# A change to a kernel

A Trainium2 kernel in raw Bass. Each change is traced through the code before it is run; then its result is given, and at the end why.

## The inputs

From the reference program:

~~~python
D_MODEL = 1024
BATCH = 1
SEQ = 256
DEPTH = 1
HEAD_DIM = 64
SWA_Q_HEADS = 8
SWA_KV_HEADS = 2
SWA_GROUP = SWA_Q_HEADS // SWA_KV_HEADS
WINDOW = 128
FOX_HEADS = 4
MLA_HEADS = 4
MLA_Q_RANK = 256
MLA_KV_RANK = 128
MLA_NOPE_DIM = 64
MLA_ROPE_DIM = 32
MLA_V_DIM = 64
ROPE_THETA = 10000.0
REL_BUCKETS = 32
REL_MAX_DIST = 128
D_FF = 2816
CONV_WIDTH = 3
Q_BLOCK = 128
EPS = 1e-6
NEG_INF = -1e30
SWA_WIDTH = SWA_Q_HEADS * HEAD_DIM
FOX_WIDTH = FOX_HEADS * HEAD_DIM
MLA_WIDTH = MLA_HEADS * MLA_V_DIM
MIX_WIDTH = SWA_WIDTH + FOX_WIDTH + MLA_WIDTH
SWA_COLS = (SWA_Q_HEADS + 2 * SWA_KV_HEADS) * HEAD_DIM
FOX_COLS = 3 * FOX_HEADS * HEAD_DIM + FOX_HEADS
MLA_COLS = MLA_Q_RANK + MLA_KV_RANK + MLA_ROPE_DIM
IN_COLS = SWA_COLS + FOX_COLS + MLA_COLS
MLA_QK_DIM = MLA_NOPE_DIM + MLA_ROPE_DIM
GLA_HEADS = 4
GLA_DK = 64
GLA_DV = 128
GLA_KEY_W = GLA_HEADS * GLA_DK
GLA_VAL_W = GLA_HEADS * GLA_DV
GLA_GATE_RANK = 16
GLA_GATE_NORMALIZER = 16.0
GLA_CHUNK = 64
def setup_inputs(seed=0):
    out = dict(first_inputs(seed))
    for name, value in second_inputs(seed + 1).items():
        if name != "x":
            out[name + "_2"] = value
    return out
def setup_inputs(seed=0):
    import zlib
    import numpy as np
    out = dict(_drawn_inputs(seed))
    spreads = {}
    factors = {'swa_sinks': 3.383,
     'b_alpha_2': 4.084,
     'gla_norm_g_2': 3.243,
     'pool_scale_2': 3.422,
     'b_router_group_2': 17.685,
     'b_router_expert_2': 27.131,
     'norm2_g_2': 2.881}
    for name, (base, spread) in spreads.items():
        noise = np.random.default_rng([zlib.crc32(name.encode()), seed]).standard_normal(out[name].shape)
        drawn = base * np.exp(spread * noise) if base else spread * noise
        out[name] = __import__('jax').numpy.asarray(drawn.astype(out[name].dtype))
    for name, factor in factors.items():
        out[name] = (out[name] * factor).astype(out[name].dtype)
    return out
~~~

## The kernel

This version passes the check below. Parts that the changes do not touch are left out, as marked.

~~~python
import math
from contextlib import ExitStack
import numpy as np
import concourse.bass as bass
from concourse import mybir
from concourse.alu_op_type import AluOpType as ALU
P = 128
S = 256
TT = S // P
D = 1024
KD = D // P
HD = 64
SWA_HEADS, SWA_KV, FOX_HEADS, MLA_HEADS = 8, 2, 4, 4
# ... lines 14 to 22 left out
FF_CHUNKS = D_FF // FF_CHUNK
FF_TILES = D_FF // P
LATE = FF_CHUNKS - 3
EPS = 1e-6
# ... lines 27 to 36 left out
SLOTS = S * TOP_K
# ... lines 38 to 40 left out
MORE = S // CH - 1
# ... lines 42 to 49 stand in the diff
DEEP, EARLY, SPARE = 22, 6, 2
UNIT = 2048
TAIL = KV_RANK + ROPE + FOX_HEADS
FOX_K = HD + 33
SWA_ORDER = [0, 4, 1, 5, 2, 6, 3, 7]
U_PROJ = 0
U_WOUT = U_PROJ + 8
U_FFN = U_WOUT + 4
U_GLA = U_FFN + 3 * FF_CHUNKS
# ... lines 59 to 63 left out
LEFT = D // 2
# ... lines 65 to 68 left out
        self.at, self.size = {}, 0
    def add(self, name, n):
        self.at[name] = (self.size, self.size + n)
# ... lines 72 to 86 left out
RC = Columns()
# ... lines 88 to 90 left out
SC = Columns()
for _n, _w in (("uq", 2 * MLA_HEADS * MLA_QK), ("ukv", MLA_HEADS * (NOPE + HD)), ("w_alpha", GLA_KEY),
               ("pool_w", POOL_G * P), ("a_low", KD * GLA_RANK), ("router", KD * (GROUPS + EXPERTS)),
               ("router_b", GROUPS + EXPERTS)):
    SC.add(_n, _w)
# ... lines 96 to 102 stand in the diff
    def __init__(self, engine, sem):
        self.engine, self.sem, self.n, self.extra = engine, sem, 0, 0
    def mark(self, instruction):
        instruction.then_inc(self.sem, 1)
# ... lines 107 to 112 left out
def build(nc, x_in, units_in, const_in, vec_in, rows_in, small_in, bias_in, out):
# ... lines 114 to 116 left out
    MUL, ADD, SUB, MAX, MIN, EQ, GT = ALU.mult, ALU.add, ALU.subtract, ALU.max, ALU.min, ALU.is_equal, ALU.is_gt
    ds = bass.ds
    mm = nc.tensor.matmul
    ctx = ExitStack()
    with ctx:
        def sb(name, shape, dt=fp32):
            return ctx.enter_context(nc.sbuf_tensor(name, shape, dt))
# ... lines 124 to 129 stand in the diff
        RWH, RWL = (sb(f"rank_w_{part}", [P, KD * GLA_RANK], f32r) for part in ("high", "low"))
        sb("early_spare", [P, UNIT - 2 * KD * GLA_RANK - CC["ones"].start])
        const = sb("const", [P, CC.size])
        vec = sb("vec", [P, VC.size])
        KEPT = RC["final"].start
        with nc.sbuf_tensor("rows", [P, KEPT], fp32) as rows:
            pass
        third_low = sb("third_low", [P, UNIT], f32r)
        with nc.sbuf_tensor("small_units", [P, 2, UNIT], fp32) as small_units:
# ... lines 139 to 151 stand in the diff
        with nc.sbuf_tensor("features_unit", [P, UNIT], fp32) as features_unit:
            pass
        sb("features_kept", [P, KD * S - 2 * KD * CH])
        junk = sb("junk", [P, D])
        ms = sb("ms", [P, len(NORM_PARTS), 8])
        rstd = sb("rstd", [P, len(NORM_PARTS), 8])
        mse = ms
        neghalf = sb("neghalf", [P, 8])
        IN_ARENA = DEEP - RING - EARLY - 3
        FFN_FLOAT32, EXPERTS_FLOAT32 = 6144, 7084
        ARENA = EXPERTS_FLOAT32 + TT * D + IN_ARENA * UNIT
# ... lines 163 to 165 left out
        psum = ctx.enter_context(nc.psum_tensor("psum", [P, 8, 512], fp32))
        with nc.sbuf_tensor("arena", [P, ARENA], fp32) as arena:
            pass
        with ExitStack() as space:
            def parts_tensor(name, shape):
                return [space.enter_context(nc.sbuf_tensor(f"{name}_{part}", [P, *shape], f32r))
                        for part in ("high", "low")]
            space.enter_context(nc.sbuf_tensor("ffn_float32", [P, FFN_FLOAT32], fp32))
            HTH, HTL = parts_tensor("ht", (KD, S))
            AFH, AFL = parts_tensor("af", (2, 2, S))
            FWH, FWL = parts_tensor("ffn_w", (2, UNIT))
        with ExitStack() as space:
# ... lines 178 to 183 stand in the diff
            def tile(self, *dims):
                n = math.prod(dims)
                v = self.space[:, self.at:self.at + n]
                self.at += n
                assert self.at <= self.space.shape[1], self.at
                if len(dims) == 1:
                    return v
                names = "abcd"[:len(dims)]
                return v.rearrange(f"p ({' '.join(names)}) -> p {' '.join(names)}",
                                   **{k: d for k, d in zip(names[1:], dims[1:])})
        def c_(name):
            return const[:, CC[name]]
        def v_(name, i):
            a = VC[name].start + i
            return vec[:, a:a + 1]
        def r_(name):
            return rows[:, RC[name]]
        def s_(name):
            return small[:, SC[name]]
        ident, ones, tri, stri, btri = c_("ident"), c_("ones"), c_("tri"), c_("stri"), c_("btri")
# ... lines 204 to 214 stand in the diff
        rot = A.tile(4, TT, (MLA_HEADS + 1) * HALF)
        FE = A.tile(TT, P)
# ... lines 217 to 228 stand in the diff
        AF = A.tile(2, 2, S)
        T2 = A.tile(TT, D)
# ... lines 231 to 236 left out
        A = Arena(arena[:, 0:FFN_FLOAT32])
        AL = A.tile(S)
        at = A.at
# ... lines 240 to 245 left out
        at = A.at
        QZ = A.tile(2, TT, 2, P)
        T1a, T1b = (arena[:, at + n * 2 * S:at + (n + 1) * 2 * S].rearrange("p (a b) -> p a b", a=2) for n in range(2))
        at = A.at
        PB = A.tile(POOL_G, PAD + S)
        YP = arena[:, at:at + POOL_G * S].rearrange("p (a b) -> p a b", a=POOL_G)
        A = Arena(arena[:, parts_end + 2 * 4 * S + 4 * UNIT:ARENA])
        SP = A.space[:, 0:KD * S].rearrange("p (a b) -> p a b", a=KD)
        V, ST = A.tile(TT, GLA_VAL), A.tile(TT, GLA_HEADS, P)
        A = Arena(ht_space)
        RS = A.space[:, 0:4 * S].rearrange("p (a b) -> p a b", a=4)
        SS, KET = A.tile(3, 2, S), A.tile(TT, GLA_KEY)
        A = Arena(hn_space)
# ... lines 259 to 261 left out
        A = Arena(rows_space)
        UP = A.tile(POOL_G, PAD + S)
        YPH, YPL = (third_low[:, n * 4 * S:(n + 1) * 4 * S].rearrange("p (a b) -> p a b", a=4) for n in range(2))
        A = Arena(arena[:, parts_end:parts_end + 2 * 4 * S])
        PA = A.tile(POOL_G, PAD + S)
        OTH, OTL = (v.rearrange("p a b c -> p (a b) c") for v in (AFH[:, :, :, :], AFL[:, :, :, :]))
        A = Arena()
# ... lines 269 to 282 left out
        with nc.sbuf_tensor("tables_ahead", [P, A.at], fp32):
# ... lines 284 to 286 left out
            with nc.sbuf_tensor("sums_kept", [P, 2 * D_EXP], fp32):
                with nc.sbuf_tensor("token_onehot", [P, 2, S], f32r) as W:
# ... lines 289 to 292 left out
        LIST = A.tile(3, TASKS)
# ... lines 294 to 297 left out
        A = Arena(ring[:, 5, :])
        MC, MS, MB, onesrow, PASS_OF, EXPERT_OF = (A.tile(NJ) for _ in range(6))
        MORE_TW, XWT = A.tile((MORE + 1) * 2 * EXPERTS), XW[:, 0]
        x_loaded, const_loaded, vec_loaded, rows_loaded, small_loaded = map(
            sem, ("x_loaded", "const_loaded", "vec_loaded", "rows_loaded", "small_loaded"))
        ident_loaded, second_loaded = sem("ident_loaded"), sem("second_loaded")
        unit_loaded = [sem(f"unit_loaded{i}") for i in range(RING)]
        kept_loaded = [sem(f"kept_loaded{i}") for i in range(6)]
        spare_loaded = [sem(f"spare_loaded{i}") for i in range(SPARE)]
        unit_used = sem("unit_used")
# ... lines 308 to 314 stand in the diff
            sem, ("lat_hn", "lat_tr", "lat_ct", "lat_up", "q_split", "qk_rot", "qk_tr", "qmt_sb", "kmt_sb"))
        fz_ready, flog_ready, flf_ready, ft_sb, fq_sb, fk_sb, fox_pads = map(
            sem, ("fz_ready", "flog_ready", "flf_ready", "ft_sb", "fq_sb", "fk_sb", "fox_pads"))
        group_tr, gt_dve, gt_act = map(sem, ("group_tr", "gt_dve", "gt_act"))
        s_done, s_read, mx_ready, exp_done, pt_done, pt_sb, pv_done, o_sb = map(
            sem, ("s_done", "s_read", "mx_ready", "exp_done", "pt_done", "pt_sb", "pv_done", "o_sb"))
        hi_ready, lo_ready, ht_hi, ht_lo, af_parts = map(sem, ("hi_ready", "lo_ready", "ht_hi", "ht_lo", "af_parts"))
# ... lines 322 to 346 left out
        last_down, last_hi, last_lo = sem("last_down"), sem("last_hi"), sem("last_lo")
# ... lines 348 to 353 stand in the diff
        slot_loaded = list(unit_loaded)
        loaded_ahead = [len(range(k, U_EXP, RING)) for k in range(RING)]
# ... lines 356 to 365 left out
        def unit(engine, n, i=0):
            if n < U_EXP:
                engine.wait_ge(unit_loaded[n % RING], 16 * (n // RING + 1) + 16 * i)
                return ring[:, n % RING, :]
            at = expert_slots[(n - U_EXP) % DEEP]
            engine.wait_ge(slot_loaded[at], 16 * (loaded_ahead[at] + (n - U_EXP) // DEEP + 1) + 16 * i)
            return slots[at]
        def splits(n):
            return n - U_FFN + 1
        def gate_of(e):
# ... lines 376 to 381 stand in the diff
            return n - 1 if n >= U_FFN + 2 else None
# ... lines 383 to 387 left out
        def split_lo(dve, n, i=0):
            dve.wait_ge(hi_ready, i * RING + splits(n))
            h, l = parts_slot(n)
            nc.vector.tensor_tensor(l, ring[:, n % RING, :], h.bitcast(fp32), SUB).then_inc(lo_ready, 1)
# ... lines 392 to 472 left out
        def _(pe):
            busy_with = HT[:, :, :].rearrange("p a b -> p (a b)")
            def stay_busy(count, bank=0, data=busy_with, n=512):
                for _ in range(count):
                    mm(psum[:, bank, 0:n], ident, data[:, 0:n], start=True, stop=True)
# ... lines 478 to 503 stand in the diff
                    if first and half == 0 and k % 2 == 0:
# ... lines 505 to 585 left out
            def group_transposes(k, bank, half=0):
                for tt in range(TT):
                    at = half * S + tt * P
                    last = nc.tensor.transpose(psum[:, bank, at:at + P], HN[:, tt, k * P:(k + 1) * P], ident)
                last.then_inc(group_tr, 1)
# ... lines 591 to 599 stand in the diff
# ... lines 600 to 685 left out
# ... lines 686 to 692 stand in the diff
# ... lines 693 to 695 left out
# ... lines 696 to 704 stand in the diff
# ... lines 705 to 716 left out
            out_quarter(0, w, 3).then_inc(unit_used, 1)
# ... lines 718 to 724 stand in the diff
# ... lines 725 to 732 left out
            out_quarter(1, w, 3).then_inc(unit_used, 1)
# ... lines 734 to 774 stand in the diff
                    for half in range(2):
# ... lines 776 to 783 left out
            def ffn_down(c, n0, i=0, ready=None, first=False, final=False):
# ... lines 785 to 789 left out
                for kk, tt, n in BY_BANKS if final else [(kk, tt, n) for kk, tt in BY_ROWS for n in range(2)]:
                    a = kk * D + n * 512
# ... lines 792 to 798 stand in the diff
# ... lines 799 to 1103 left out
        def _(act):
            step = Chain(act, act_steps)
            def mean_squares(event, parts, ready=None, dump=junk):
                assert len(parts) <= NORM_PARTS[event]
                at = D
                for n, part in enumerate(parts):
                    if ready is not None:
                        act.wait_ge(x_ready, ready + n)
                    if event == 0:
                        act.wait_ge((x_loaded, second_loaded)[n], 16)
                    size = part.free_size()
                    if at + size > D:
                        if event + n > 0:
                            act.wait_ge(squares_summed, parts_before(event) + n)
                        at = 0
# ... lines 1119 to 1158 stand in the diff
                if half == 1:
                    last.then_inc(hi_ready, 1)
            def take_transposes(stage, gain):
                for b in (1, 3):
# ... lines 1163 to 1165 left out
                    else:
                        for k in range(2):
                            last = nc.scalar.activation(HT[:, 2 * b + k, :], psum[:, b, k * S:(k + 1) * S], ACT.Copy,
                                                        scale=v_(gain, 2 * b + k))
                    last.then_inc(ht_act, 1)
# ... lines 1171 to 1177 stand in the diff
                act.wait_ge(mx_ready, s + 1)
# ... lines 1179 to 1190 left out
            def group_scale(event):
# ... lines 1192 to 1200 stand in the diff
            exps(0)
# ... lines 1202 to 1237 left out
            for tt in range(TT):
                last = copy(KMT[0:MLA_QK, :, tt * P:(tt + 1) * P],
# ... lines 1240 to 1248 stand in the diff
            act.wait_ge(fox_pads, 1)
# ... lines 1250 to 1252 left out
            for s in range(8, HEADS):
# ... lines 1254 to 1256 left out
                if s + 2 < HEADS:
# ... lines 1258 to 1269 stand in the diff
                for at, k in enumerate(K_ORDER):
                    b = k // 2
                    if k % 2 == 0:
                        act.wait_ge(tr_done, 4 * (stage - (stage >= 2)) + b + 1)
                    else:
# ... lines 1275 to 1281 stand in the diff
            def ffn(c, i=0):
                split_hi(act, U_FFN + 2 + 3 * c, i)
                act.wait_ge(unit_used, i * 6 + (U_FFN + 1 + 3 * c if c else U_FFN + 2))
# ... lines 1285 to 1329 left out
            act.wait_ge(unit_used, U_LATE + 5)
# ... lines 1331 to 1338 stand in the diff
            copy(AL[0:GLA_RANK, :], psum[0:GLA_RANK, 3, 0:S]).then_inc(al_sb, 1)
# ... lines 1340 to 1388 left out
            for j in range(4):
                act.wait_ge(merged, j + 1)
                copy(HTH[:, 2 * j:2 * j + 2, :], HT[:, 2 * j:2 * j + 2, :]).then_inc(merged_hi, 1)
                if j == 1:
                    split_hi(act, U_WOUT2)
# ... lines 1394 to 1402 stand in the diff
            for tt in range(TT):
                act.wait_ge(rstd_ready, roots_before(10) + tt + 1)
# ... lines 1405 to 1506 left out
        def _(pool):
            nc.gpsimd.memset(neghalf[:, :], -0.5).then_inc(pool_steps, 1)
            pool.wait_ge(pool_steps, 1)
            steps = 1
            def inverse_roots(event):
                n = NORM_PARTS[event] // roots_of(event)
                for k in range(roots_of(event)):
# ... lines 1514 to 1521 stand in the diff
# ... lines 1522 to 1527 left out
            with pool.Fori(0, FF_CHUNKS // 2) as i:
# ... lines 1529 to 1535 stand in the diff
            for n, (dst, src, g) in enumerate(((PA, UP, 0), (PB, PA, 1), (PA, PB, 2), (PB, PA, 3))):
# ... lines 1537 to 1549 left out
        def _(dve):
            step = Chain(dve, dve_steps)
            V_ = nc.vector
            tt_op, ts_op, stt = V_.tensor_tensor, V_.tensor_scalar, V_.scalar_tensor_tensor
            def add_eps(event):
                n = NORM_PARTS[event] // roots_of(event)
                for a in range(0, NORM_PARTS[event], n):
                    dve.wait_ge(squares_summed, parts_before(event) + a + n)
                    ts_op(mse[:, event, a:a + n], ms[:, event, a:a + n], EPS, None, ADD).then_inc(eps_added, 1)
            def roots_ready(event, n=None):
                dve.wait_ge(rstd_ready, roots_before(event) + (n or roots_of(event)))
# ... lines 1561 to 1569 stand in the diff
                    if gain is None:
                        last = V_.tensor_copy(HT[:, 2 * b:2 * b + 2, :], proj_bank(b))
                    else:
                        for k in range(2):
# ... lines 1574 to 1617 stand in the diff
                b = SM[:, s % NS, :]
                if s >= NS:
                    dve.wait_ge(pt_done, s - NS + 1)
# ... lines 1621 to 1640 left out
            def group_scale(event):
                add_eps(event)
# ... lines 1643 to 1650 stand in the diff
# ... lines 1651 to 1717 left out
            for tt in range(TT):
                last = V_.tensor_copy(QMT[0:MLA_QK, :, tt * P:(tt + 1) * P],
# ... lines 1720 to 1742 stand in the diff
                    stt(HTL[:, k, :], psum[:, 4 + k // 2, (k % 2) * S:(k % 2 + 1) * S], v_(gain, k),
                        HTH[:, k, :].bitcast(fp32), MUL, SUB).then_inc(ht_lo, 1)
# ... lines 1745 to 1792 left out
# ... lines 1793 to 1800 stand in the diff
# ... lines 1801 to 1906 left out
# ... lines 1907 to 1915 stand in the diff
            tt_op(X[:, 1, LEFT:], X[:, 1, LEFT:], psum[:, 7, :], ADD).then_inc(x_ready, 1)
# ... lines 1917 to 2189 left out
    mixed = np.concatenate([*(np.arange(h * HD, (h + 1) * HD) for h in SWA_ORDER), np.arange(a_width + F, D),
                            np.arange(a_width, a_width + F)])
# ... lines 2192 to 2197 left out
    q, k, v, r, low, pool, gg, gp = np.split(w, np.cumsum(widths)[:-1], axis=1)
# ... lines 2199 to 2204 left out
    pairs = np.concatenate([eg, eu], axis=2)
    halves = pairs.reshape(EXPERTS, 2, HALF_K, P, 2 * D_EXP).transpose(1, 0, 3, 2, 4).reshape(2, EXPERTS, P, UNIT)
# ... lines 2207 to 2210 left out
    for name, src in (("attn_pre", "attn_pre_norm"), ("group", "group_norm"), ("ffn_pre", "ffn_pre_norm"),
                      ("norm1", "norm1_g_2"), ("norm2", "norm2_g_2"), ("q_lat", "q_latent_norm"),
                      ("kv_lat", "kv_latent_norm"), ("pool_scale", "pool_scale_2"), ("gla", "gla_norm_g_2"),
                      ("conv", "conv_w"), ("conv_b", "conv_b")):
# ... lines 2215 to 2241 left out
~~~

## The check

Each version is built for the chip and then run in the instruction-level simulator with its race detector on. The run must end, and the outputs must be finite and agree with the reference within bounds. A version can fail by a data race, a semaphore race, a deadlock, NaN or inf, wrong values, a read of memory that it has not written, or a refusal by the build. The simulator fills memory that was never written with NaN and refuses most reads of bytes that still belong to an earlier tile.

## Change 1, to the kernel above

~~~diff
--- before.py
+++ after.py
@@ -42,8 +42,9 @@
 TASKS = SLOTS // CH
 D_EXP = 256
 HALF_K = KD // 2
-NORM_PARTS = (2, 4, 2, 2, 2, 2, 2, 2, 2, 8, 2, 1, 1)
+NORM_PARTS = (2, 4, 2, 2, 2, 4, 4, 4, 4, 8, 2, 1, 1)
 WHOLE = (2, 3, 4)
+BORDERS = (5, 6, 7, 8)
 FINAL = 11
 GROUP_SPANS = {2: slice(0, 512), 3: slice(512, 768), 4: slice(768, 1024)}
 RING = 6
@@ -96,7 +97,7 @@
 def parts_before(event):
     return sum(NORM_PARTS[:event])
 def roots_of(event):
-    return 2 if NORM_PARTS[event] == 2 and event not in WHOLE else 1
+    return 2 if event in BORDERS or NORM_PARTS[event] == 2 and event not in WHOLE else 1
 def roots_before(event):
     return sum(roots_of(e) for e in range(event))
 class Chain:
@@ -124,6 +125,8 @@
         def sem(name):
             return ctx.enter_context(nc.semaphore(name))
         ring = sb("ring", [P, RING, UNIT])
+        with nc.sbuf_tensor("first_odd", [P, 2, UNIT], f32r) as first_odd:
+            pass
         spare_units = sb("spare_units", [P, SPARE, UNIT])
         with nc.sbuf_tensor("early_unit", [P, UNIT], fp32) as early_unit:
             pass
@@ -139,13 +142,14 @@
             pass
         sb("rows_kept", [P, KEPT - UNIT])
         assert RC["ffn_post"].stop == UNIT
-        sb("small_spare", [P, 3 * UNIT - KEPT - SC["a_low"].stop])
+        small_spare = sb("small_spare", [P, 3 * UNIT - KEPT - SC["a_low"].stop])
         small = sb("small", [P, SC.size])
         X = sb("X", [P, TT, D])
         final_row = X[:, 0, :]
         with nc.sbuf_tensor("HN", [P, TT, D], fp32) as HN:
             pass
         third_high = sb("third_high", [P, UNIT], f32r)
+        DIAG = HN[:, 0, 0:TT * P].rearrange("p (a b) -> p a b", a=TT)
         with nc.sbuf_tensor("HT", [P, KD, S], fp32) as HT:
             pass
         XW = sb("xw", [P, 2, KD, CH])
@@ -178,6 +182,14 @@
             space.enter_context(nc.sbuf_tensor("experts_float32", [P, EXPERTS_FLOAT32], fp32))
             YH = space.enter_context(nc.sbuf_tensor("weighted", [P, 2, D], f32r))
             more_units = space.enter_context(nc.sbuf_tensor("more_units", [P, IN_ARENA, UNIT], fp32))
+        MIX_AT, TOKENS_AT = 6216, 17032
+        with ExitStack() as space:
+            space.enter_context(nc.sbuf_tensor("heads_float32", [P, MIX_AT], fp32))
+            MIXH, MIXL = parts_tensor("mixed", (KD, S))
+            space.enter_context(nc.sbuf_tensor("heads_float32_too", [P, TOKENS_AT - MIX_AT - 2 * KD * S], fp32))
+            first_even_high = space.enter_context(nc.sbuf_tensor("first_even_high", [P, UNIT], f32r))
+            space.enter_context(nc.sbuf_tensor("after_high", [P, ARENA - TOKENS_AT - 2 * UNIT], fp32))
+            first_even_low = space.enter_context(nc.sbuf_tensor("first_even_low", [P, UNIT], f32r))
         class Arena:
             def __init__(self, space=None):
                 self.at, self.space = 0, arena if space is None else space
@@ -204,11 +216,13 @@
         causal, iota = c_("causal"), c_("iota")
         A = Arena()
         bias = A.tile(SWA_HEADS, P + S)
+        QF, KF, VF = A.tile(FOX_HEADS, S), A.tile(FOX_HEADS, S), A.tile(TT, 256)
+        assert A.at <= MIX_AT
         QA, KA, VA = A.tile(4, S), A.tile(S), A.tile(TT, P)
-        QF, KF, VF = A.tile(FOX_HEADS, S), A.tile(FOX_HEADS, S), A.tile(TT, 256)
         CQ, CK = A.tile(TT, Q_RANK), A.tile(TT, 164)
         CQT, CKT = A.tile(2, S), A.tile(S)
         QM, KM = A.tile(TT, MLA_HEADS, MLA_QK), A.tile(TT, MLA_HEADS, MLA_QK)
+        assert A.at >= MIX_AT + 2 * KD * S
         VM = A.tile(TT, MLA_HEADS, HD)
         QMT, KMT = A.tile(MLA_HEADS, S), A.tile(MLA_HEADS, S)
         QR = A.tile(TT, MLA_HEADS + 1, ROPE)
@@ -217,12 +231,11 @@
         FT = FE.rearrange("p a b -> p (a b)")
         fz, fabs, fexp, flog = (A.tile(TT, FOX_HEADS) for _ in range(4))
         NS = 3
-        SM = A.tile(NS, P + S + 2)
+        SM = Arena(small_spare).tile(NS, P + S + 2)
         PT = A.tile(2, 3, P)
         O = A.tile(TT, D)
         nmax, psums, rsum = A.tile(HEADS, 2), A.tile(HEADS, 2), A.tile(HEADS, 2)
-        assert A.at <= ARENA - KD * S
-        MIXT = arena[:, ARENA - KD * S:ARENA].rearrange("p (a b) -> p a b", a=KD)
+        assert A.at <= TOKENS_AT
         A = Arena()
         U = A.tile(2, 4, S)
         G = A.tile(2, 2, S)
@@ -308,7 +321,7 @@
         squares_summed, eps_added, rstd_ready = map(sem, ("squares_summed", "eps_added", "rstd_ready"))
         hn_dve, hn_act, tr_done, ht_dve, ht_act = map(sem, ("hn_dve", "hn_act", "tr_done", "ht_dve", "ht_act"))
         x_ready, y_done, t2_ready = sem("x_ready"), sem("y_done"), sem("t2_ready")
-        half_done, half_squares = sem("half_done"), sem("half_squares")
+        half_done = sem("half_done")
         bias_loaded = sem("bias_loaded")
         evac_dve, evac_act = sem("evac_dve"), sem("evac_act")
         lat_hn, lat_tr, lat_ct, lat_up, q_split, qk_rot, qk_tr, qmt_sb, kmt_sb = map(
@@ -348,6 +361,7 @@
         more_done, more_back, last_rows, out_first, out_second, out_stored = map(
             sem, ("more_done", "more_back", "last_rows", "out_first", "out_second", "out_stored"))
         up_conv, pool_zero = sem("up_conv"), sem("pool_zero")
+        first_parts = sem("first_parts")
         dve_steps, act_steps, pool_steps = sem("dve_steps"), sem("act_steps"), sem("pool_steps")
         block = ctx.enter_context(nc.Block())
         slots = [ring[:, k, :] for k in range(RING)]
@@ -376,6 +390,10 @@
             return U_EXP if e == 0 else U_EXP - 1 + 3 * e
         def down_of(e):
             return UNITS - 1 if e == EXPERTS - 1 else U_EXP + 4 + 3 * e
+        BY_POOL = [*range(U_WOUT, U_FFN)]
+        FIRST_PIECES = 4
+        def first_slot(n):
+            return (first_odd[:, 0, :], first_odd[:, 1, :]) if n % 2 else (first_even_high[:, :], first_even_low[:, :])
         def parts_slot(n):
             return FWH[:, n % 2, :], FWL[:, n % 2, :]
         def slot_free_at(n):
@@ -478,26 +496,35 @@
             def transposes(stage):
                 for tt in range(TT):
                     if stage == 4:
-                        pe.wait_ge(x_ready, 7 + tt)
+                        pe.wait_ge(x_ready, 9 + tt)
                         late = 2 if tt == 1 else None
                     else:
                         late = None
                         pe.wait_ge(hn_dve, (2 * stage + 2 if stage else 1) + tt)
-                        if tt == 1:
-                            pe.wait_ge(hn_act, stage + 3 if stage else 1)
-                    src = X if stage == 4 else HN
                     for b in range(KD // 2):
                         if b == late:
-                            pe.wait_ge(x_ready, 9)
+                            pe.wait_ge(x_ready, 11)
                         for k in range(2):
                             at = k * S + tt * P
-                            last = nc.tensor.transpose(psum[:, (4 if stage in (2, 3) else 0) + b, at:at + P],
-                                                       src[:, tt, (2 * b + k) * P:(2 * b + k + 1) * P], ident)
+                            o = psum[:, (4 if stage in (2, 3) else 0) + b, at:at + P]
+                            x = X[:, tt, (2 * b + k) * P:(2 * b + k + 1) * P]
+                            if stage == 4:
+                                last = nc.tensor.transpose(o, x, ident)
+                            else:
+                                last = mm(o, x, DIAG[:, tt, :], start=True, stop=True)
                         if tt == 1:
                             last.then_inc(tr_done, 1)
             def ht_ready(stage, k):
                 times = {0: 1, 4: 3}[stage] + k // 4
                 pe.wait_ge(ht_act if k // 2 % 2 else ht_dve, times)
+            def by_parts(o, l, r, start, stop):
+                pairs = ((0, 0), (0, 1), (1, 0))[0:2 * len(l) - 1]
+                for a, b in pairs:
+                    last = mm(o, l[a], r[b], start=start and (a, b) == pairs[0], stop=stop and (a, b) == pairs[-1])
+                return last
+            def first_unit(n):
+                pe.wait_ge(first_parts, FIRST_PIECES * (BY_POOL.index(n) + 1))
+                return first_slot(n)
             def feature_quarter(bank, w, q, first=False):
                 half = q // 2
                 for k in range(4 * (q % 2), 4 * (q % 2) + 4):
@@ -591,9 +618,10 @@
             def out_quarter(j, w, q):
                 kk, tt = q // 2, 1 - q % 2
                 for n in range(2):
-                    last = mm(psum[:, 4 + 2 * tt + n, :], MIXT[:, 2 * j + kk, tt * P:(tt + 1) * P],
-                              w[:, kk * D + n * 512:kk * D + n * 512 + 512],
-                              start=j == 0 and kk == 0, stop=j == 3 and kk == 1)
+                    last = by_parts(psum[:, 4 + 2 * tt + n, :],
+                                    [v[:, 2 * j + kk, tt * P:(tt + 1) * P] for v in (MIXH, MIXL)],
+                                    [v[:, kk * D + n * 512:kk * D + n * 512 + 512] for v in w],
+                                    j == 0 and kk == 0, j == 3 and kk == 1)
                 return last
             key_value_unit(4, unit(pe, U_PROJ)).then_inc(unit_used, 1)
             w = unit(pe, U_PROJ + 1)
@@ -686,7 +714,7 @@
             feature_quarter(5, w, 0)
             feature_quarter(5, w, 1)
             pe.wait_ge(hn_dve, 3)
-            pe.wait_ge(hn_act, 2)
+            pe.wait_ge(hn_act, 1)
             pe.wait_ge(pt_sb, SWA_HEADS)
             for k in range(4):
                 group_transposes(k, (4, 2)[k // 2], k % 2)
@@ -696,9 +724,8 @@
             feature_quarter(5, w, 2)
             logits(9)
             feature_quarter(5, w, 3).then_inc(unit_used, 1)
-            pe.wait_ge(gt_dve, 1)
-            pe.wait_ge(gt_act, 1)
-            w = unit(pe, U_WOUT)
+            pe.wait_ge(gt_dve, 4)
+            w = first_unit(U_WOUT)
             out_quarter(0, w, 0)
             turn(8)
             logits(10)
@@ -718,7 +745,7 @@
             values(10)
             turn(11)
             logits(13)
-            w = unit(pe, U_WOUT + 1)
+            w = first_unit(U_WOUT + 1)
             out_quarter(1, w, 0)
             values(11)
             turn(12)
@@ -734,41 +761,36 @@
             values(14)
             turn(15)
             pe.wait_ge(hn_dve, 4)
-            pe.wait_ge(hn_act, 3)
+            pe.wait_ge(hn_act, 2)
             pe.wait_ge(s_read, HEADS)
             for k in range(2):
                 group_transposes(4 + k, k)
-            w = unit(pe, U_WOUT + 2)
+            w = first_unit(U_WOUT + 2)
             values(15)
-            pe.wait_ge(gt_dve, 2)
-            pe.wait_ge(gt_act, 2)
             for q in range(4):
+                if q % 2 == 0:
+                    pe.wait_ge(gt_dve, 5 + q // 2)
                 last = out_quarter(2, w, q)
             last.then_inc(unit_used, 1)
             pe.wait_ge(hn_dve, 5)
-            pe.wait_ge(hn_act, 4)
+            pe.wait_ge(hn_act, 3)
             for k in range(2):
                 group_transposes(6 + k, k)
-            w = unit(pe, U_WOUT + 3)
-            pe.wait_ge(gt_dve, 3)
-            pe.wait_ge(gt_act, 3)
-            out_quarter(3, w, 1)
-            out_quarter(3, w, 3).then_inc(half_done, 1)
-            for n in range(2):
-                for kk in range(2):
-                    last = mm(psum[:, 6 + n, :], MIXT[:, 6 + kk, P:2 * P], w[:, kk * D + n * 512:kk * D + n * 512 + 512],
-                              start=False, stop=kk == 1)
-                last.then_inc((half_done, unit_used)[n], 1)
+            w = first_unit(U_WOUT + 3)
+            for tt in range(TT):
+                for n in range(2):
+                    for kk in range(2):
+                        if tt == n == 0:
+                            pe.wait_ge(gt_dve, 7 + kk)
+                        last = by_parts(psum[:, 4 + 2 * tt + n, :],
+                                        [v[:, 6 + kk, tt * P:(tt + 1) * P] for v in (MIXH, MIXL)],
+                                        [v[:, kk * D + n * 512:kk * D + n * 512 + 512] for v in w], False, kk == 1)
+                    last.then_inc(unit_used if tt == n == 1 else half_done, 1)
             stay_busy(4)
             transposes(2)
             def parts(n, i=0):
                 pe.wait_ge(lo_ready, i * RING + splits(n))
                 return parts_slot(n)
-            def by_parts(o, l, r, start, stop):
-                pairs = ((0, 0), (0, 1), (1, 0))[0:2 * len(l) - 1]
-                for a, b in pairs:
-                    last = mm(o, l[a], r[b], start=start and (a, b) == pairs[0], stop=stop and (a, b) == pairs[-1])
-                return last
             def ffn_up(c, n0, i=0, first=False):
                 for g in range(2):
                     w = parts(n0 + g, i)
@@ -792,7 +814,7 @@
                     last = by_parts(psum[:, 4 + 2 * tt + n, :],
                                     [v[:, c % 2, kk, tt * P:(tt + 1) * P] for v in (AFH, AFL)],
                                     [v[:, a:a + 512] for v in w], first and kk == 0, final and kk == 1)
-                    if final and kk == 1 and (tt, n) in ((0, 1), (1, 0)):
+                    if final and kk == 1 and (tt, n) != (1, 1):
                         last.then_inc(half_done, 1)
                 last.then_inc(unit_used, 1)
             ffn_up(0, U_FFN, first=True)
@@ -1119,40 +1141,22 @@
                     nc.scalar.activation(dump[:, at:at + size], part, ACT.Square, scale=size ** -0.5,
                                          accum_out=ms[:, event, n:n + 1]).then_inc(squares_summed, 1)
                     at += size
-            def norm(event, ready=None):
-                mean_squares(event, [X[:, tt, :] for tt in range(TT)], ready)
-                scale_right(event)
-            def scale_right(event):
-                act.wait_ge(rstd_ready, roots_before(event) + 2)
-                right = slice(LEFT, D)
-                nc.scalar.activation(HN[:, 1, right], X[:, 1, right], ACT.Copy, scale=rstd[:, event, 1:2]).then_inc(hn_act, 1)
-            def branch_squares(event, done):
-                act.wait_ge(half_done, done + 1)
-                act.wait_ge(squares_summed, parts_before(event))
-                nc.scalar.activation(junk[:, :], psum[:, 4:6, :].rearrange("p a b -> p (a b)"), ACT.Square,
-                                     scale=D ** -0.5, accum_out=ms[:, event, 0:1]).then_inc(squares_summed, 1)
-                if event == 5:
-                    split_hi_half(U_FFN + 1, 0)
-                act.wait_ge(half_done, done + 2)
-                act.wait_ge(squares_summed, parts_before(event) + 1)
-                nc.scalar.activation(junk[:, 0:512], psum[:, 6, :], ACT.Square, scale=D ** -0.5,
-                                     accum_out=ms[:, event, 2:3]).then_inc(half_squares, 1)
+            def half_square(event, b, part):
+                act.wait_ge(squares_summed, parts_before(event) + max(b - 1, 0))
+                nc.scalar.activation(junk[:, b % 2 * LEFT:(b % 2 + 1) * LEFT], part, ACT.Square, scale=D ** -0.5,
+                                     accum_out=ms[:, event, b:b + 1]).then_inc(squares_summed, 1)
+            def branch_squares(event, border):
+                for b in range(3):
+                    act.wait_ge(half_done, 3 * border + b + 1)
+                    half_square(event, b, psum[:, 4 + b, :])
+                    if event == 5 and b == 1:
+                        split_hi_half(U_FFN + 1, 0)
                 act.wait_ge(unit_used, U_FFN if event == 5 else U_GLA)
-                nc.scalar.activation(junk[:, 512:D], psum[:, 7, :], ACT.Square, scale=D ** -0.5,
-                                     accum_out=ms[:, event, 1:2]).then_inc(squares_summed, 1)
-            def norm_in_halves(event, ready):
-                act.wait_ge(x_ready, ready)
-                act.wait_ge(squares_summed, parts_before(event))
-                nc.scalar.activation(junk[:, :], X[:, 0, :], ACT.Square, scale=D ** -0.5,
-                                     accum_out=ms[:, event, 0:1]).then_inc(squares_summed, 1)
-                act.wait_ge(x_ready, ready + 1)
-                act.wait_ge(squares_summed, parts_before(event) + 1)
-                nc.scalar.activation(junk[:, 0:LEFT], X[:, 1, 0:LEFT], ACT.Square, scale=D ** -0.5,
-                                     accum_out=ms[:, event, 2:3])
-                act.wait_ge(x_ready, ready + 2)
-                nc.scalar.activation(junk[:, LEFT:D], X[:, 1, LEFT:D], ACT.Square, scale=D ** -0.5,
-                                     accum_out=ms[:, event, 1:2]).then_inc(squares_summed, 1)
-                scale_right(event)
+                half_square(event, 3, psum[:, 7, :])
+            def norm_in_halves(event, border):
+                for b in range(4):
+                    act.wait_ge(x_ready, 4 * border + b + 1)
+                    half_square(event, b, X[:, b // 2, b % 2 * LEFT:(b % 2 + 1) * LEFT])
             def split_hi_half(n, half):
                 part = slice(half * UNIT // 2, (half + 1) * UNIT // 2)
                 last = copy(parts_slot(n)[0][:, part], unit(act, n)[:, part])
@@ -1171,7 +1175,7 @@
             def copy(out_, in_):
                 return nc.scalar.activation(out_, in_, ACT.Copy)
             act.dma_start(ident, const_in[:, CC["ident"]]).then_inc(ident_loaded, 16)
-            norm(0)
+            mean_squares(0, [X[:, tt, :] for tt in range(TT)])
             act.wait_ge(vec_loaded, 16)
             take_transposes(0, "attn_pre")
             def exps(s):
@@ -1192,9 +1196,10 @@
                 act.wait_ge(rstd_ready, roots_before(event + 1))
                 nc.scalar.activation(HN[:, 1, GROUP_SPANS[event]], O[:, 1, GROUP_SPANS[event]], ACT.Copy,
                                      scale=rstd[:, event, 1:2]).then_inc(hn_act, 1)
-            def group_gain(k, bank, half):
-                return nc.scalar.activation(MIXT[:, k, :], psum[:, bank, half * S:(half + 1) * S], ACT.Copy,
-                                            scale=v_("group", k))
+            def group_high(k, bank, half):
+                act.wait_ge(group_tr, k - k % 2 + 2 if k < 4 else k + 1)
+                nc.scalar.activation(MIXH[:, k, :], psum[:, bank, half * S:(half + 1) * S], ACT.Copy,
+                                     scale=v_("group", k)).then_inc(gt_act, 1)
             act.wait_ge(unit_used, U_PROJ + 1)
             copy(KA, psum[:, 4, 0:S])
             copy(VA, psum[:, 4, S:2 * S].rearrange("p (a b) -> p a b", a=TT)).then_inc(evac_act, 1)
@@ -1240,9 +1245,8 @@
                             psum[0:MLA_QK, 6 + tt, :].rearrange("p (h n) -> p h n", h=MLA_HEADS))
             last.then_inc(kmt_sb, 1)
             group_scale(2)
-            act.wait_ge(group_tr, 4)
-            group_gain(2, 2, 0)
-            group_gain(3, 2, 1).then_inc(gt_act, 1)
+            for k in range(4):
+                group_high(k, (4, 2)[k // 2], k % 2)
             exps(8)
             exps(9)
             act.wait_ge(unit_used, U_PROJ + 8)
@@ -1258,12 +1262,12 @@
                     exps(s + 2)
                 if s == 13:
                     group_scale(3)
-            act.wait_ge(group_tr, 6)
-            group_gain(5, 1, 0).then_inc(gt_act, 1)
+            for k in range(2):
+                group_high(4 + k, k, 0)
             group_squares(4, 4)
             group_scale(4)
-            act.wait_ge(group_tr, 8)
-            group_gain(7, 1, 0).then_inc(gt_act, 1)
+            for k in range(2):
+                group_high(6 + k, k, 0)
             split_hi(act, U_FFN)
             branch_squares(5, 0)
             def high_tokens(stage, gain):
@@ -1275,7 +1279,7 @@
                         act.wait_ge(ht_lo, (stage - 2) * KD + K_ORDER.index(k - 1) + 1)
                     nc.scalar.activation(HTH[:, k, :], psum[:, 4 + b, k % 2 * S:(k % 2 + 1) * S], ACT.Copy, scale=v_(gain, k)
                                          ).then_inc(ht_hi, 1)
-            norm_in_halves(6, 1)
+            norm_in_halves(6, 0)
             split_hi_half(U_FFN + 1, 1)
             high_tokens(2, "ffn_pre")
             c0, cb = VC["conv"].start, VC["conv_b"].start
@@ -1331,8 +1335,8 @@
             copy(AFH[:, LATE % 2], AF[:, LATE % 2]).then_inc(last_hi, 1)
             copy(RWH[:, :], s_("a_low")).then_inc(rank_hi, 1)
             split_hi(act, U_GLA)
-            branch_squares(7, 2)
-            norm_in_halves(8, 4)
+            branch_squares(7, 1)
+            norm_in_halves(8, 1)
             high_tokens(3, "norm1")
             split_hi(act, U_GLA + 1)
             act.wait_ge(al_done, 1)
@@ -1394,9 +1398,9 @@
                     split_hi(act, U_WOUT2 + 1)
             split_hi(act, U_WOUT2 + 2)
             split_hi(act, U_WOUT2 + 3)
-            mean_squares(10, [X[:, 0, :]], 7)
+            mean_squares(10, [X[:, 0, :]], 9)
             take_transposes(4, None)
-            act.wait_ge(x_ready, 9)
+            act.wait_ge(x_ready, 11)
             act.wait_ge(squares_summed, parts_before(10) + 1)
             nc.scalar.activation(junk[:, :], X[:, 1, :], ACT.Square, scale=D ** -0.5, accum_out=ms[:, 10, 1:2]
                                  ).then_inc(squares_summed, 1)
@@ -1514,8 +1518,50 @@
                     pool.wait_ge(eps_added, roots_before(event) + k + 1)
                     nc.gpsimd.tensor_tensor(rstd[:, event, k * n:(k + 1) * n], mse[:, event, k * n:(k + 1) * n],
                                             neghalf[:, 0:n], ALU.pow).then_inc(rstd_ready, 1)
-            for event in range(7):
-                inverse_roots(event)
+            def stepped(instruction):
+                nonlocal steps
+                instruction.then_inc(pool_steps, 1)
+                steps += 1
+                pool.wait_ge(pool_steps, steps)
+            def token_roots(event):
+                halves = NORM_PARTS[event] // TT
+                for tt in range(TT):
+                    at = halves * tt
+                    pool.wait_ge(squares_summed, parts_before(event) + at + 1)
+                    stepped(nc.gpsimd.tensor_scalar(mse[:, event, at:at + 1], ms[:, event, at:at + 1], EPS, None, ADD))
+                    if halves == 2:
+                        pool.wait_ge(squares_summed, parts_before(event) + at + 2)
+                        stepped(nc.gpsimd.tensor_tensor(mse[:, event, at + 1:at + 2], mse[:, event, at:at + 1],
+                                                        ms[:, event, at + 1:at + 2], ADD))
+                    nc.gpsimd.tensor_tensor(rstd[:, event, tt:tt + 1], mse[:, event, at + halves - 1:at + halves],
+                                            neghalf[:, 0:1], ALU.pow).then_inc(rstd_ready, 1)
+            def first_unit(n):
+                nonlocal steps
+                pool.wait_ge(unit_loaded[n % RING], 16 * (n // RING + 1))
+                if n >= BY_POOL[0] + 2:
+                    pool.wait_ge(unit_used, n - 1)
+                high, low = first_slot(n)
+                size = UNIT // FIRST_PIECES
+                for piece in range(FIRST_PIECES):
+                    at = slice(piece * size, (piece + 1) * size)
+                    nc.gpsimd.tensor_copy(high[:, at], ring[:, n % RING, at]).then_inc(pool_steps, 1)
+                for piece in range(FIRST_PIECES):
+                    at = slice(piece * size, (piece + 1) * size)
+                    pool.wait_ge(pool_steps, steps + piece + 1)
+                    nc.gpsimd.tensor_tensor(low[:, at], ring[:, n % RING, at], high[:, at].bitcast(fp32), SUB
+                                            ).then_inc(first_parts, 1)
+                steps += FIRST_PIECES
+            token_roots(0)
+            inverse_roots(1)
+            first_unit(U_WOUT)
+            first_unit(U_WOUT + 1)
+            inverse_roots(2)
+            first_unit(U_WOUT + 2)
+            inverse_roots(3)
+            first_unit(U_WOUT + 3)
+            inverse_roots(4)
+            for event in (5, 6):
+                token_roots(event)
             def activations(c, i=0):
                 pool.wait_ge(gelu_done, i * 2 + (c + 1))
                 pool.wait_ge(up_conv, i * 2 + (c + 1))
@@ -1529,7 +1575,7 @@
                 activations(0, i)
                 activations(1, i)
             for event in (7, 8):
-                inverse_roots(event)
+                token_roots(event)
             pool.wait_ge(pool_zero, 1)
             pool.wait_ge(pool_in, 2)
             t0 = PAD
@@ -1561,9 +1607,9 @@
             def add_eps_of(event, tt):
                 dve.wait_ge(squares_summed, parts_before(event) + tt + 1)
                 ts_op(mse[:, event, tt:tt + 1], ms[:, event, tt:tt + 1], EPS, None, ADD).then_inc(eps_added, 1)
-            def scale(event, tt, columns=slice(0, D)):
+            def diagonal(event, tt):
                 roots_ready(event, tt + 1)
-                ts_op(HN[:, tt, columns], X[:, tt, columns], rstd[:, event, tt:tt + 1], None, MUL).then_inc(hn_dve, 1)
+                ts_op(DIAG[:, tt, :], ident, rstd[:, event, tt:tt + 1], None, MUL).then_inc(hn_dve, 1)
             def take_transposes(stage, gain):
                 for b in (0, 2):
                     dve.wait_ge(tr_done, 4 * (stage - (stage >= 2)) + b + 1)
@@ -1574,44 +1620,41 @@
                             last = ts_op(HT[:, 2 * b + k, :], psum[:, b, k * S:(k + 1) * S], v_(gain, 2 * b + k), None,
                                          MUL)
                     last.then_inc(ht_dve, 1)
-            def add_halves(event):
-                dve.wait_ge(squares_summed, parts_before(event) + 2)
-                stt(mse[:, event, 1:2], ms[:, event, 1:2], EPS, ms[:, event, 2:3], ADD, ADD).then_inc(eps_added, 1)
-            def add_branch(event, row, done):
-                halves = (slice(0, LEFT), slice(LEFT, D))
-                def weighted(tt, columns, bank):
-                    tt_op(T2[:, tt, columns], bank, r_(row)[:, columns], MUL).then_inc(t2_ready, 1)
-                def added(tt, columns, ready):
-                    dve.wait_ge(t2_ready, done + ready)
+            def split_lo_half(n, half):
+                part = slice(half * UNIT // 2, (half + 1) * UNIT // 2)
+                dve.wait_ge(hi_ready, splits(n))
+                h, l = parts_slot(n)
+                last = tt_op(l[:, part], ring[:, n % RING, part], h[:, part].bitcast(fp32), SUB)
+                if half == 1:
+                    last.then_inc(lo_ready, 1)
+            def add_branch(event, row, border, n):
+                halves = [(tt, slice(half * LEFT, (half + 1) * LEFT)) for tt in range(TT) for half in range(2)]
+                def weighted(b):
+                    tt, columns = halves[b]
+                    dve.wait_ge(squares_summed, parts_before(event) + b + 1)
+                    tt_op(T2[:, tt, columns], psum[:, 4 + b, :], r_(row)[:, columns], MUL).then_inc(t2_ready, 1)
+                def added(b):
+                    tt, columns = halves[b]
+                    dve.wait_ge(t2_ready, 4 * border + b + 1)
                     roots_ready(event, tt + 1)
                     stt(X[:, tt, columns], T2[:, tt, columns], rstd[:, event, tt:tt + 1], X[:, tt, columns], MUL, ADD
                         ).then_inc(x_ready, 1)
-                add_eps_of(event, 0)
-                weighted(0, slice(0, D), psum[:, 4:6, :].rearrange("p a b -> p (a b)"))
-                added(0, slice(0, D), 1)
-                dve.wait_ge(half_squares, done // 3 + 1)
-                weighted(1, halves[0], psum[:, 6, :])
-                add_halves(event)
-                weighted(1, halves[1], psum[:, 7, :])
-                added(1, halves[0], 2)
-                add_eps_of(event + 1, 0)
-                added(1, halves[1], 3)
-                dve.wait_ge(x_ready, done + 1)
-                scale(event + 1, 0)
-                add_halves(event + 1)
-                dve.wait_ge(x_ready, done + 3)
-                scale(event + 1, 1, halves[0])
+                for tt in range(TT):
+                    for half in range(2):
+                        weighted(2 * tt + half)
+                    for half in range(2):
+                        added(2 * tt + half)
+                for tt in range(TT):
+                    diagonal(event + 1, tt)
+                    split_lo_half(n, tt)
             V_.memset(QF[HD:FOX_K], 0.0)
             V_.memset(KF[HD:FOX_K], 0.0)
             step(V_.memset(FE, 0.0))
             V_.memset(QF[FOX_K - 1:FOX_K], -HD ** 0.5)
             V_.memset(KF[HD:HD + 1], HD ** 0.5).then_inc(fox_pads, 1)
-            dve.wait_ge(x_loaded, 16)
-            add_eps_of(0, 0)
-            scale(0, 0)
-            dve.wait_ge(second_loaded, 16)
-            add_eps_of(0, 1)
-            scale(0, 1, slice(0, LEFT))
+            dve.wait_ge(ident_loaded, 16)
+            for tt in range(TT):
+                diagonal(0, tt)
             dve.wait_ge(vec_loaded, 16)
             take_transposes(0, "attn_pre")
             def maxima(s):
@@ -1643,8 +1686,10 @@
                 roots_ready(event)
                 ts_op(HN[:, 0, GROUP_SPANS[event]], O[:, 0, GROUP_SPANS[event]], rstd[:, event, 0:1], None, MUL
                       ).then_inc(hn_dve, 1)
-            def group_gain(k, bank, half):
-                return ts_op(MIXT[:, k, :], psum[:, bank, half * S:(half + 1) * S], v_("group", k), None, MUL)
+            def group_low(k, bank, half):
+                dve.wait_ge(gt_act, k - k % 2 + 2 if k < 4 else k + 1)
+                stt(MIXL[:, k, :], psum[:, bank, half * S:(half + 1) * S], v_("group", k), MIXH[:, k, :].bitcast(fp32),
+                    MUL, SUB).then_inc(gt_dve, 1)
             dve.wait_ge(unit_used, U_PROJ + 2)
             V_.tensor_copy(QA[:, 0:2, :], proj_bank(5)).then_inc(evac_dve, 1)
             dve.wait_ge(rows_loaded, 16)
@@ -1720,23 +1765,21 @@
                                       psum[0:MLA_QK, tt, :].rearrange("p (h n) -> p h n", h=MLA_HEADS))
             last.then_inc(qmt_sb, 1)
             group_scale(2)
-            dve.wait_ge(group_tr, 2)
-            group_gain(0, 4, 0)
-            group_gain(1, 4, 1).then_inc(gt_dve, 1)
+            for k in range(4):
+                group_low(k, (4, 2)[k // 2], k % 2)
             for s in range(8, 14):
                 maxima(s)
             take_outputs(2)
             maxima(14)
             group_scale(3)
             maxima(15)
-            dve.wait_ge(group_tr, 5)
-            group_gain(4, 0, 0).then_inc(gt_dve, 1)
+            for k in range(2):
+                group_low(4 + k, k, 0)
             take_outputs(3)
             group_scale(4)
-            dve.wait_ge(group_tr, 7)
-            group_gain(6, 0, 0).then_inc(gt_dve, 1)
-            split_lo(dve, U_FFN)
-            add_branch(5, "attn_post", 0)
+            for k in range(2):
+                group_low(6 + k, k, 0)
+            add_branch(5, "attn_post", 0, U_FFN)
             def low_tokens(done, gain):
                 for at, k in enumerate(K_ORDER):
                     dve.wait_ge(ht_hi, done + at + 1)
@@ -1793,8 +1836,7 @@
             tt_op(AFL[:, par], AF[:, par], AFH[:, par].bitcast(fp32), SUB).then_inc(last_lo, 1)
             dve.wait_ge(rank_hi, 1)
             tt_op(RWL[:, :], s_("a_low"), RWH[:, :].bitcast(fp32), SUB).then_inc(rank_lo, 1)
-            split_lo(dve, U_GLA)
-            add_branch(7, "ffn_post", 3)
+            add_branch(7, "ffn_post", 1, U_GLA)
             low_tokens(KD, "norm1")
             split_lo(dve, U_GLA + 1)
             V_.memset(QZ, 0.0)
@@ -1907,9 +1949,9 @@
             merged_low(3)
             for n in range(2, 4):
                 split_lo(dve, U_WOUT2 + n)
-            dve.wait_ge(half_done, 5)
+            dve.wait_ge(half_done, 7)
             tt_op(X[:, 0, :], X[:, 0, :], psum[:, 4:6, :].rearrange("p a b -> p (a b)"), ADD).then_inc(x_ready, 1)
-            dve.wait_ge(half_done, 6)
+            dve.wait_ge(half_done, 8)
             tt_op(X[:, 1, 0:LEFT], X[:, 1, 0:LEFT], psum[:, 6, :], ADD).then_inc(x_ready, 1)
             add_eps_of(10, 0)
             dve.wait_ge(unit_used, U_EXP)
~~~

### Trace

1. Hunks in order.
- `NORM_PARTS` events 5 to 8 become 4; `BORDERS`, `roots_of`.
- New tensors: `first_odd` (f32r, 2×UNIT), named `small_spare`, `DIAG` view of `HN[:, 0, 0:256]`, `MIXH`/`MIXL`, `first_even_high`/`first_even_low` over the arena.
- Arena order: `QF, KF, VF` first; `SM` moves to `small_spare`; `MIXT` goes.
- Semaphores: `half_squares` goes, `first_parts` comes.
- PE: `transposes` uses `DIAG` matmuls; `out_quarter` uses `by_parts`; new counts on `x_ready`, `hn_act`, `gt_dve`, `half_done`.
- ACT: `half_square`, `group_high`; `scale_right` goes.
- Pool: `token_roots`, `first_unit`.
- DVE: `diagonal`, `split_lo_half`, new `add_branch`, `group_low`, `half_done` 7 and 8.

2. Where does `first_odd` lie? Its `with` block ends in `pass`, so the next allocation, `spare_units = sb("spare_units", [P, SPARE, UNIT])`, starts at the same address. With `SPARE` = 2 both are 2×2048×4 = 16384 bytes, an exact overlay. U_WOUT = 8 and U_FFN = 12, so Pool writes `first_odd` for n = 9 and n = 11. For n = 9 the only wait in `first_unit` before its first write is `unit_loaded[3]` ≥ 32. The loads and readers of `spare_units` are left out.

3. Even slots. `first_even_high` is arena floats 17032..19080, and `assert A.at <= TOKENS_AT` keeps the attention tiles below it. `first_even_low` is the last UNIT of the arena. `ARENA` = 7084 + 2048 + IN_ARENA×2048 with IN_ARENA = 22−6−6−3 = 7, so 23468, and the low part is 21420..23468, where `MIXT` was. The `ExitStack` adds up to 17032 + 2048 + 2340 + 2048 = 23468, no growth.

4. `MIXH`/`MIXL` cover floats 6216..10312. `bias` (8×384 = 3072) plus `QF`, `KF` (1024 each) and `VF` (512) end at 5632, below 6216. Then `QA` 5632..6656, `KA` ..6912, `VA` ..7168, `CQ` ..7680, `CK` ..8008, `CQT` ..8520, `CKT` ..8776, `QM` ..9544, `KM` ..10312, which meets the assertion exactly. `MIXH` (6216..8264) overlays `QA` to part of `CQT`; `MIXL` overlays the rest up to `KM`.

5. Are those tiles dead at the first write? `group_high(0)` waits `group_tr` ≥ 2. PE issues the group transposes after `hn_dve` 3, `hn_act` 1 and `pt_sb` ≥ 8. Those scales read `O`, so the SWA matmuls on `QA`, `KA`, `VA` stand earlier in PE's stream, and the Trainium skill, "PSUM — Partial Sum Buffer", states that matmuls start and complete in program order. ACT writes after its `KMT` copy and DVE after its `QMT` copy, both evacuations of what PE derived from `QM`, `KM`. The DVE and ACT accesses to `CQ`, `CK`, `QM`, `KM` are left out; nothing printed touches them later.

6. Group banks. k = 0, 1 use bank 4, k = 2, 3 bank 2. ACT waits `group_tr` 2, 2, 4, 4; DVE waits `gt_act` 2, 2, 4, 4, so DVE enters a bank only after both ACT reads of it. PE waits `gt_dve` ≥ 4 before `out_quarter(0)` writes bank 4. For k = 4..7 both waits are k+1, on banks 0, 1, 0, 1. The transposes for k = 6, 7 follow PE's waits `gt_dve` 5 and 6, which free banks 0 and 1. `gt_dve` 7 and 8 guard the last unit, and `stay_busy(4)` on bank 0 comes after them.

7. Pool `first_unit`. `token_roots(0)` takes `steps` from 1 to 3. n = 8: copies raise `pool_steps` to 4..7, waits are 4..7, `steps` = 7. n = 9 ends at 11, n = 10 at 15, n = 11 at 19. PE waits `first_parts` 4, 8, 12, 16. Slot reuse: n = 10 waits `unit_used` ≥ 9, the increment on `out_quarter(0, w, 3)`; n = 11 waits 10, from `out_quarter(1, w, 3)`. PE raises `unit_used` for unit n only after Pool's reads, so a ring refill keyed to it stays ordered.

8. Can Pool's order deadlock? n = 9 needs ring slot 3, freed by projection unit 3, which precedes the transposes needing `inverse_roots(2)` (PE is at unit 7 there). n = 10 needs `unit_used` 9 and precedes `inverse_roots(3)`; PE reaches 9 before its `hn_dve` 4 wait. n = 11 needs 10, also reached before that wait. No cycle appears.

9. Norm counts. `parts_before(5)` = 12, then 16, 20, 24. `roots_of` stays 2 for events 0 and 5 to 8, so `rstd_ready` totals are unchanged. `eps_added` changes: `inverse_roots` waits `pool.wait_ge(eps_added, roots_before(event) + k + 1)`. In the passing version DVE raised `eps_added` once per root, twice for event 0 through `add_eps_of(0, 0)` and `add_eps_of(0, 1)`. Both calls are removed, and `token_roots` raises only `pool_steps` and `rstd_ready`.

10. Run it. `roots_of(0)` = 2, so `roots_before(1)` = 2. Event 1 has 4 parts and is not in `BORDERS`, so one root: `inverse_roots(1)` waits `eps_added` ≥ 3. `add_eps(1)` loops once (n = 4, range(0, 4, 4)) and leaves `eps_added` = 1. The next increments come from `group_scale(2)`, `(3)`, `(4)`, one each. Value 3 needs `group_scale(3)`, but DVE's `group_scale(2)` executes `roots_ready(2)`, a wait for `rstd_ready` ≥ `roots_before(2)` + 1 = 4. Pool has raised it to 2 and stands at its wait. So `eps_added` cannot pass 2, even with `add_eps(2)`. The wait line is printed as unchanged context, and `roots_before` still sums every event. Does another producer fill the gap? The passing version matched `eps_added` one to one with roots for events 0 to 6, all Pool's waits being `roots_before + k + 1`, and the diff adds no `eps_added` increment. Pool waits on DVE, DVE waits on Pool: a cycle on every schedule. The latent norm of event 1 also needs `rstd_ready` 3, so the halt probably comes there, with `eps_added` = 1.

11. Before the halt. `diagonal(0, tt)` waits `ident_loaded` and `rstd_ready` 1, 2, writes 128 columns of `DIAG`, raises `hn_dve` to 1, 2; PE waits 1 + tt. `mm(o, x, DIAG)` gives x transposed times rstd per token, [128, 128] fp32 into 128 columns of a bank. PE's read of `X` is ordered behind the load through `mean_squares`, Pool and DVE. Pool's `mse` aliases `ms` in place, after `squares_summed`. Pool's f32r writes touch SBUF only; whether Pool may output float32r, the Trainium skill does not say.

12. Later counts, briefly. `half_done` is 1..3, then 4..6 from `ffn_down`, then 7, 8. `x_ready` is 4 per border, so 9..11 at stage 4. `hn_act` loses four increments and its waits become 1, 2, 3. `t2_ready` uses 4×border + b + 1. These agree.

13. Weighing. The `eps_added` shortfall of step 10 is certain on every schedule and is met at event 1, ahead of the overlay of step 2, since `first_unit` follows `inverse_roots(1)` on Pool. A build refusal over the float32r outputs would come earlier, but no printed line shows one. The forecast is a deadlock at `inverse_roots(1)`.

Verdict before the run: it deadlocks (chance of passing: 5 in 100).

### Result

The version deadlocked.

~~~text
DeadlockException: Deadlock detected!
simulate(): machine quiescent with 25 timeline(s) still parked — deadlock:
  core 0 I-4469: parked on SemWait { wait: SyncWait { sync_type: semaphore, id: 149, ant_name: Some("ft_sb"), wait_mode: sem_ge_imm, wait_value: Some(1), wait_reg: None }, receive_overhead_ns: 4 }
  core 0 I-5997: parked on SemWait { wait: SyncWait { sync_type: semaphore, id: 123, ant_name: Some("eps_added"), wait_mode: sem_ge_imm, wait_value: Some(3), wait_reg: None }, receive_overhead_ns: 35 }
  core 0 I-609: parked on SemWait { wait: SyncWait { sync_type: semaphore, id: 137, ant_name: Some("lat_hn"), wait_mode: sem_ge_imm, wait_value: Some(1), wait_reg: None }, receive_overhead_ns: 29 }
[cut]
~~~

## Why change 1 failed

Another version passed the same check. Against the failing version:

~~~diff
--- before.py
+++ after.py
@@ -100,6 +100,8 @@
     return 2 if event in BORDERS or NORM_PARTS[event] == 2 and event not in WHOLE else 1
 def roots_before(event):
     return sum(roots_of(e) for e in range(event))
+def eps_before(event):
+    return sum(roots_of(e) for e in range(event) if e not in (0, *BORDERS))
 class Chain:
     def __init__(self, engine, sem):
         self.engine, self.sem, self.n, self.extra = engine, sem, 0, 0
@@ -1515,7 +1517,7 @@
             def inverse_roots(event):
                 n = NORM_PARTS[event] // roots_of(event)
                 for k in range(roots_of(event)):
-                    pool.wait_ge(eps_added, roots_before(event) + k + 1)
+                    pool.wait_ge(eps_added, eps_before(event) + k + 1)
                     nc.gpsimd.tensor_tensor(rstd[:, event, k * n:(k + 1) * n], mse[:, event, k * n:(k + 1) * n],
                                             neghalf[:, 0:n], ALU.pow).then_inc(rstd_ready, 1)
             def stepped(instruction):
~~~

The change removes `add_eps_of(0, 0)` and `add_eps_of(0, 1)` from DVE and computes event 0's roots in Pool's `token_roots`, which raises only `pool_steps` and `rstd_ready`. The unchanged wait `pool.wait_ge(eps_added, roots_before(event) + k + 1)` still counts event 0's two roots. For `inverse_roots(1)`, `roots_before(1)` = 2, so Pool asks for 3. That is I-5997, parked on `eps_added` with value 3.

Event 1 has one root and so one increment. The second, from `add_eps(2)`, stands behind DVE's wait for `rstd_ready` ≥ 3. The third needs `group_scale(3)`, which stands behind DVE's wait for `rstd_ready` ≥ 4, while Pool has raised it only to 2. I-609 on `lat_hn` likely waits for the latent norm that needs event 1's root; I-4469 on `ft_sb` is likely parked downstream.

The rule comes from the code: a wait value must be reachable by increments that do not depend on the waiter getting past that wait. In the kernel before the change, DVE's two increments for event 0 made the count agree.

The repair's `eps_before` leaves out event 0 and `BORDERS`, so events 1 to 4 wait for 1, 2, 3, 4, each met by that event's own increment. This cures the fault. A chip would hang too (not run): the Trainium skill, "Debugging Trainium Hangs", names unsatisfiable semaphore waits as a cause of hangs.

The trace in hindsight. Steps 9 and 10 decided it: the wait for 3 matches I-5997, and the wait on `lat_hn` fits the halt placed at event 1. Step 12 miscounts: `hn_act` loses three increments, not four, since `scale_right` ran only for events 0, 6 and 8. Its waits 1, 2, 3 are right, and the slip did not touch the verdict. The other counts of step 12 hold on recount.

Step 10 took the call `add_eps(1)` and the absence of another producer from left-out lines; the hang confirms the shortfall. Steps 2, 5 and 8 also rested partly on left-out lines. The run started, so the build accepted Pool's float32r outputs, which closes the doubt of steps 11 and 13. The passing version keeps the overlays of steps 2 to 5 and the counts of step 12, so the checker accepts them; on a chip they are not run.

To carry over. When a change moves a step from one engine to another and drops its increments of a cumulative semaphore, recount every unchanged wait whose value is a running sum over earlier events, as `roots_before` is for `eps_added`.
